# A change to a kernel

A Trainium2 kernel in raw Bass. Each change is traced through the code before it is run; then its result is given, and at the end why.

## The inputs

From the reference program:

~~~python
D_MODEL = 1024
BATCH = 1
SEQ = 512
DEPTH = 1
SSM_WIDTH = D_MODEL // 2
SSM_GROUP = 16
SSM_GROUPS = SSM_WIDTH // SSM_GROUP
SSM_STATE = 64
NSA_HEADS = 8
NSA_KV_GROUPS = 2
HEADS_PER_GROUP = NSA_HEADS // NSA_KV_GROUPS
HEAD_DIM = 64
NSA_WIDTH = NSA_HEADS * HEAD_DIM
CMP_STRIDE = 16
CMP_BLOCK = 2 * CMP_STRIDE
CMP_HIDDEN = 2 * HEAD_DIM
SEL_BLOCK = 64
SEL_TOP_K = 16
WINDOW = 512
Q_BLOCK = 128
D_FF = 4 * D_MODEL
N_MIXERS = 2
KV_WIDTH = 3 * 2 * NSA_KV_GROUPS * HEAD_DIM
IN_WIDTH = SSM_WIDTH + NSA_WIDTH + KV_WIDTH + 3 * NSA_HEADS + N_MIXERS * D_MODEL
EPS = 1e-6
NEG_INF = -1e30
FORCE_BONUS = 1e4
GRID_W = 64
CTX_LEN = 256
D_MIX = D_MODEL
ML_HEADS = 4
ML_HEAD_DIM = 128
ML_WIDTH = ML_HEADS * ML_HEAD_DIM
HG_HEADS = 4
HG_HEAD_DIM = 128
HG_WIDTH = HG_HEADS * HG_HEAD_DIM
ML_COLS = 4 * ML_WIDTH + 4 * ML_HEADS
HG_COLS = 5 * HG_WIDTH
IN_COLS = ML_COLS + HG_COLS
CONV_W = 3
D_FF_2 = 2816
ML_CHUNK = 64
HG_CHUNK = 32
N_MOD = 6
F32 = jnp.float32
def setup_inputs(seed=0):
    out = dict(first_inputs(seed))
    for name, value in second_inputs(seed + 1).items():
        if name != "x":
            out[name + "_2"] = value
    return out
def setup_inputs(seed=0):
    import zlib
    import numpy as np
    out = dict(_drawn_inputs(seed))
    spreads = {}
    factors = {'norm1_g': 6.871,
     'ssm_a_re': 200.0,
     'ssm_a_im': 67.976,
     'ssm_log_dt': 71.592,
     'ssm_b_re': 139.16,
     'ssm_b_im': 132.656,
     'ssm_c_re': 136.72,
     'ssm_c_im': 132.408,
     'ssm_b_glu': 62.05,
     'cmp_pe_k': 8.0,
     'cmp_pe_v': 2.999,
     'q_norm_g': 8.0,
     'k_norm_g': 8.0,
     'norm2_g': 3.147,
     'ctx_2': 5.391,
     'b_mod_2': 2.895,
     'norm1_w_2': 4.337,
     'mlstm_norm_w_2': 56.096,
     'hgrn_lb_logits_2': 24.356,
     'hgrn_norm_w_2': 4.666,
     'c_ctx_2': 4.317,
     'mlstm_conv_w_2': 5.318,
     'norm2_w_2': 8.0}
    for name, (base, spread) in spreads.items():
        noise = np.random.default_rng([zlib.crc32(name.encode()), seed]).standard_normal(out[name].shape)
        drawn = base * np.exp(spread * noise) if base else spread * noise
        out[name] = __import__('jax').numpy.asarray(drawn.astype(out[name].dtype))
    for name, factor in factors.items():
        out[name] = (out[name] * factor).astype(out[name].dtype)
    return out
~~~

## The kernel

This version passes the check below. Parts that the changes do not touch are left out, as marked.

~~~python
import concourse.bass as bass
from concourse import mybir
from contextlib import ExitStack
F32 = mybir.dt.float32
F32R = mybir.dt.float32r
U8 = mybir.dt.uint8
ACT = mybir.ActivationFunctionType
ALU = mybir.AluOpType
AX = mybir.AxisListType
ds = bass.ds
P = 128
T, C, D = 512, 256, 1024
S = C + T
TT, CT, DT = T // P, C // P, D // P
ST = CT + TT
EPS = 1e-6
GROUPS, GROUP, STATE = 32, 16, 64
STEP = P // GROUP
CHUNKS = T // STEP
UT = GROUPS * GROUP // P
# ... lines 21 to 26 left out
FT = FF // P
# ... lines 28 to 47 left out
TILES = (("params", 4), ("x", DT), ("u", UT), ("q", 4), ("kernel", 8), ("bt", 8), ("kv", 6), ("gates", 1),
         ("state", 4), ("v_tok", 2), ("qk_norm", 6), ("y", 4), ("o_nsa", 4), ("glu", UT), ("merge", 32),
         ("out1", DT), ("up1_0", FT // 2), ("down1_0", DT), ("up1_1", FT // 2), ("down1_1", DT),
         ("ctx", 4), ("gate_rows", 2), ("v2", 12), ("gate_cols", 1), ("hg_in", 16), ("hg", 64), ("ml", 32),
         ("out2", DT), ("up2_0", 24), ("down2_0", DT), ("up2_1", 20), ("down2_1", DT), ("final", 8))
CHUNK_OF = (("u", 2), ("q", 2), ("kv", 3), ("mod0", 8), ("cmp", 2), ("mod1", 8), ("mod2", 8), ("glu", 1),
            ("merge", 16), ("out1", 4),
            ("up1_0", 8), ("down1_0", 8), ("up1_1", 8), ("down1_1", 8), ("v2", 4), ("hg_in", 8), ("ml_in", 8),
            ("ml_o", 8), ("out2", 4), ("up2_0", 12), ("down2_0", 8), ("up2_1", 10), ("down2_1", 8))
def offsets(plan):
    at, out = 0, {}
# ... lines 59 to 62 left out
T0, C0 = offsets(TILES), offsets(CHUNK_OF)
BANKS, SLOTS = 4, 2
ARENA = 34 * 1024 - 160
(LOG_DT, DT_, AR_DT, ANGLE, TURNS, SIN_H, SIN, COS, MAG, MAG_STEP, DEN, NR, FR, FI, TMP, _1, _2, _3, _4) = range(19)
PR, PI = 20, 20 + STEP + 1
E1C, E1S, E8C, E8S = 38, 39, 40, 41
S5_TERMS = 44
TWO_PI = 6.283185307179586
TURN_A = 6.28125
TURN_B = 0.0019350051879882812
# ... lines 73 to 80 stand in the diff
SUMS = 2 * SEGS + 16
PRE_F, SUF_B, PRE_B, CTX_F = (2 * SEGS + k for k in (0, 4, 8, 10))
LEVELS = (64, 32, 16, 8, 4, 2, 1)
UNITS = 11
DIAG, PAIRS, HALVES, CONTEXT = 7, 8, 9, 10
ML_AFTER = 1, 3, 3
TINY = 1e-37
class Steps:
    def __init__(self, eng, sem):
        self.eng, self.sem, self.base, self.n = eng, sem, 0, 0
    def mark(self, ins):
        ins.then_inc(self.sem, 1)
        self.n += 1
        return self.base + self.n
    def wait(self, value):
        self.eng.wait_ge(self.sem, value)
# ... lines 97 to 104 left out
def two_block_program(nc, a, out):
    ctx = ExitStack()
    with ctx:
# ... lines 108 to 112 left out
        def sem(name):
            return ctx.enter_context(nc.semaphore(name))
# ... lines 115 to 135 left out
        hT_hi, = parts(hT_hi=(DT, T))
        hT = sb("hT", [P, DT, T])
        ring = sb("ring", [P, SLOTS, DT * 2 * P])
# ... lines 139 to 144 left out
        act_hi, act_lo, h_lo, w_hi, w_lo = parts(act_hi=(FT // 2, T), act_lo=(FT // 2, T), h_lo=(DT, T),
                                                 w_hi=(SLOTS, DT * 2 * P), w_lo=(SLOTS, DT * 2 * P))
        arena = sb("arena", [P, ARENA])
        def area(at, *shape):
            n = 1
            for k in shape:
                n *= k
            v = arena[:, at:at + n]
            names = "abcd"[:len(shape)]
            if len(shape) > 1:
                v = v.rearrange(f"p ({' '.join(names)}) -> p {' '.join(names)}",
                                **{k: s for k, s in zip(names[1:], shape[1:])})
            return v
        K = 1024
# ... lines 159 to 175 left out
        AT = 8 * K + GROUPS * (STEP + 1) * GROUP
# ... lines 177 to 192 left out
        y_ssm = area(8 * K, UT, T)
# ... lines 194 to 205 left out
        N = AT + 2 * K
        qn = area(N, 2, T)
        score = area(N + K, 2, 2, T)
        prob = area(N + 3 * K, 2, 2, T)
        probT = area(N + 5 * K, 2, 2, T)
        bias = area(N + 7 * K, 2, T)
        cscore = area(N + 8 * K, 2, NCMP)
        cprob = area(N + 8 * K + 64, 2, NCMP)
        cprobT = area(N + 8 * K + 128, 2, P)
        cbias = area(N + 8 * K + 384, 2, TT, NCMP)
        stats = area(N + 8 * K + 640, 2, 16)
        kcg = area(N + 8 * K + 672, NCMP)
# ... lines 218 to 226 stand in the diff
        relu2 = root
        ml_q = area(0, MH, T)
        hg_g = area(2 * K, MH, T)
        y_all = area(0, 2 * MH, T)
        ml_k = area(4 * K, MH, S)
        hg_q = area(7 * K, MH, T)
        hg_k = area(9 * K, MH, 2, S)
        sums = area(15 * K, MH, SUMS)
        at = 15 * K + MH * SUMS
# ... lines 236 to 240 left out
        ctx_tok = area(W2, CT, D)
# ... lines 242 to 253 left out
        at = W2 + CT * T + TT * T // 2 + 2 * TT * P
        y_tok = area(at, TT, P)
        squared = area(at + TT * P, TT, P)
        at = W2 + 6 * S
# ... lines 258 to 294 left out
        acc = banks[:BANKS]
# ... lines 296 to 301 left out
        loaded = [sem(f"chunk_loaded{i}") for i in range(SLOTS)]
        chunk_used = sem("chunk_used")
        acc_full = sem("acc_full")
        acc_out = [sem(f"acc_out{i}") for i in range(BANKS)]
        dve_step, act_step, pool_step = sem("dve_step"), sem("act_step"), sem("pool_step")
        consts = sem("consts")
        params, x_in, w_small = sem("params"), sem("x_in"), sem("w_small")
        sq_ready, sq_used = sem("sq_ready"), sem("sq_used")
        rstd_ready, h_ready = sem("rstd_ready"), sem("h_ready")
        s5_exp, s5_angle, s5_sin, s5_small, s5_bbar, pows_ready = (
            sem(n) for n in ("s5_exp", "s5_angle", "s5_sin", "s5_small", "s5_bbar", "pows_ready"))
        ca_ready, rot_ready, decay_ready = (sem(n) for n in ("ca_ready", "rot_ready", "decay_ready"))
        u_out, u_in, toep_zero, toep_in = (sem(n) for n in ("u_out", "u_in", "toep_zero", "toep_in"))
        e_swapped, z_scanned, z_swapped, xprev_ready = (sem(n) for n in ("e_swapped", "z_scanned", "z_swapped", "xprev_ready"))
        y_out, y_in, y_sum, gelu_done, yssm_ready = (sem(n) for n in ("y_out", "y_in", "y_sum", "gelu_done", "yssm_ready"))
        silu_ready, mod_full, mod_out, mod_in, mod_flipped, mod_ready = (
            sem(n) for n in ("silu_ready", "mod_full", "mod_out", "mod_in", "mod_flipped", "mod_ready"))
        mod_stored = [sem(f"mod_stored{k}") for k in range(2)]
        kv_in, blocks_ready = sem("kv_in"), sem("blocks_ready")
        hid_full, hid_ready, kc_full, kc_sq, kc_mean, kc_ready, vc_full, vc_ready = (
            sem(n) for n in ("hid_full", "hid_ready", "kc_full", "kc_sq", "kc_mean", "kc_ready", "vc_full", "vc_ready"))
        qk_sq, qk_rstd, k_normed, k_dup = (sem(n) for n in ("qk_sq", "qk_rstd", "k_normed", "k_dup"))
        qn_ready, score_full, cscore_full, score_ready, prob_ready, cprob_ready = (
            sem(n) for n in ("qn_ready", "score_full", "cscore_full", "score_ready", "prob_ready", "cprob_ready"))
# ... lines 326 to 331 stand in the diff
        ctx_in, h_scaled = sem("ctx_in"), sem("h_scaled")
        g16_ready, rows_in, neg_ready, ln_ready, rows_ready, max_out, cols_ready = (
            sem(n) for n in ("g16_ready", "rows_in", "neg_ready", "ln_ready", "rows_ready", "max_out", "cols_ready"))
        lb_logit, lb_sig, lb_ready, same_ready, ones_ready = (
            sem(n) for n in ("lb_logit", "lb_sig", "lb_ready", "same_ready", "ones_ready"))
        z_ctx, z_ready, f_ready, logf_ready, sums_ready, sums_kept = (
            sem(n) for n in ("z_ctx", "z_ready", "f_ready", "logf_ready", "sums_ready", "sums_kept"))
        diff_ready, exp_ready, kq_ready, hg_o, hg_rstd, hg_y, hg_flipped, hg_done = (
            sem(n) for n in ("diff_ready", "exp_ready", "kq_ready", "hg_o", "hg_rstd", "hg_y", "hg_flipped", "hg_done"))
        max_in, qk_conv, qk_ready, gap_ready, w_ready, p_ready, p_masked, ml_o, ml_h, ml_rstd, ml_y = (
            sem(n) for n in ("max_in", "qk_conv", "qk_ready", "gap_ready", "w_ready", "p_ready", "p_masked", "ml_o",
                             "ml_h", "ml_rstd", "ml_y"))
        conv_ready, silu2_ready, gated_ready, gated_hi_ready, act2_ready = (
            sem(n) for n in ("conv_ready", "silu2_ready", "gated_ready", "gated_hi_ready", "act2_ready"))
        keys_ready = sem("keys_ready")
        out_ready = sem("out_ready")
        def rows(at, name, src, tile=0):
# ... lines 349 to 383 left out
        def value(part):
            return part.bitcast(F32)
# ... lines 386 to 390 left out
        def full(eng, t, more=0):
            eng.wait_ge(acc_full, t + 1 + more)
        def copied(eng, t, more=0):
            eng.wait_ge(acc_out[t % BANKS], t // BANKS + 1 + more)
        def out_of(t, ins):
            ins.then_inc(acc_out[t % BANKS], 1)
        cells = iter(range(2, 24))
        def free(eng, place, n=1):
            cell = tick[:, next(cells)].unsqueeze(1)
            (eng.copy(cell, zero[:]) if eng is nc.scalar else eng.memset(cell, 0.0)).then_inc(place, n)
# ... lines 401 to 403 left out
        def _(sp):
            skipped = [0]
            def load(n, *pairs, i=0, per=0, split=None):
                if split is not None:
                    sp.wait_ge(split_ready, split + 1 + i * per)
                elif n >= SLOTS or per:
                    sp.wait_ge(chunk_used, n - SLOTS + 1 - skipped[0] + i * per)
                for dst, src in pairs:
                    sp.dma_start(dst, src).then_inc(loaded[n % SLOTS], 16)
            def columns(n, w, at, width, **kw):
                dst = ring[:, n % SLOTS, 0:DT * width].rearrange("p (k n) -> p k n", n=width)
                src = w[:, at:at + width] if isinstance(at, int) else w[:, ds(at, width)]
                src = src.rearrange("(k p) n -> p k n", p=P)
                half = DT // 2
                load(n, (dst[:, :half], src[:, :half]), (dst[:, half:], src[:, half:]), **kw)
            x_v = a["x"][0].rearrange("(t p) c -> p t c", p=P)
            for t in range(TT):
                sp.dma_start(x_tok[:, t], x_v[:, t]).then_inc(x_in, 16)
            w_in = a["w_in"][0]
            width = 2 * P
            for n in range(7):
                columns(n, w_in, n * width, width)
            def modulation(g):
                with sp.Fori(0, 4) as i:
                    for k in range(2):
                        columns(C0[f"mod{g}"] + k, a["w_mod_2"][0], i * (2 * width) + (8 * g + k) * width, width, i=i, per=2)
            modulation(0)
            for n in range(2):
                w1 = (a["cmp_wk1"], a["cmp_wv1"])[n][0].rearrange("(k p) n -> p k n", p=P)
                c = C0["cmp"] + n
                dst = ring[:, c % SLOTS, :].rearrange("p (k n) -> p k n", n=P)
                load(c, (dst[:, 0:8], w1[:, 0:8]), (dst[:, 8:16], w1[:, 8:16]))
            modulation(1)
            modulation(2)
            g = C0["glu"]
            w_glu = a["ssm_w_glu"][0].rearrange("(k p) n -> p k n", p=P)
# ... lines 440 to 463 stand in the diff
                with sp.Fori(0, 2) as i:
                    for k in range(4):
                        w = a["w_down"][0][h * FF // 2 + k % 2 * D:h * FF // 2 + (k % 2 + 1) * D, :]
                        columns(n + k, w, i * (2 * width) + k // 2 * width, width, i=i, per=4, split=q + k - 2)
            skipped[0] += SPLITS1 - 1
            w_in2 = a["w_in_2"][0]
            hg_at = mgate_at + 4 * MH
            for m, at in enumerate((hg_at + 3 * MH * P, 2 * MH * P)):
                for k in range(2):
                    n = C0["v2"] + 2 * m + k
                    dst = ring[:, n % SLOTS, :].rearrange("p (k n) -> p k n", k=DT // 2)
                    src = w_in2[k * D // 2:(k + 1) * D // 2, at:at + MH * P].rearrange("(k p) n -> p k n", p=P)
                    load(n, (dst[:, 0:2], src[:, 0:2]), (dst[:, 2:4], src[:, 2:4]),
                         split=SPLITS1 - SLOTS + k if m == 0 else None)
            def pairs(n, w, ats, i, per, split=None):
                dst = ring[:, n % SLOTS, :].rearrange("p (m k n) -> p m k n", m=2, k=DT)
                load(n, *[(dst[:, m], w[:, ds(at, P)].rearrange("(k p) n -> p k n", p=P)) for m, at in enumerate(ats)],
                     i=i, per=per, split=split)
            with sp.Fori(0, MH) as i:
                for k, (m0, m1) in enumerate(((0, 1), (2, 4))):
# ... lines 484 to 487 left out
            with sp.Fori(0, MH) as i:
                for k in range(2):
                    n = C0["ml_o"] + k
                    dst = ring[:, n % SLOTS, 0:DT // 2 * P].rearrange("p (k n) -> p k n", n=P)
# ... lines 492 to 494 left out
            for h, width2 in enumerate(F2_HALF):
# ... lines 496 to 508 left out
                with sp.Fori(0, 2) as i:
                    for k in range(4):
                        dst = ring[:, (n + k) % SLOTS, 0:width2 * P].rearrange("p (k n) -> p k n", n=P)
                        src = a["w_down_2"][0][rows2, ds(i * (4 * P) + k * P, P)].rearrange("(k p) n -> p k n", p=P)
                        half = width2 // 2
                        load(n + k, (dst[:, :half], src[:, :half]), (dst[:, half:], src[:, half:]), i=i, per=4,
                             split=q + k - 2)
            out_v = out[0].rearrange("(t p) c -> p t c", p=P)
            for t in range(TT):
                for k in range(2):
                    copied(sp, T0["final"] + 2 * t + k)
                sp.dma_start(out_v[:, t], out_tok[:, t]).then_inc(stored, 16)
            sp.wait_ge(stored, 16 * TT)
        @block.gpsimd
        def _(pool):
# ... lines 524 to 527 left out
            pool.memset(mean_d[:], 1.0 / D).then_inc(consts, 1)
# ... lines 529 to 593 left out
            pool.wait_ge(merged_ready, 2)
# ... lines 595 to 616 left out
            with pool.Fori(0, MH) as i:
                pool.wait_ge(sums_kept, i + 2)
                for u, m in enumerate(LEVELS):
                    full(pool, unit_tiles(u - 2)[0] if u >= 2 else unit_tiles(CONTEXT - u)[1] - 16, 16 * i)
                    def split(x):
# ... lines 622 to 651 left out
            def low(n, q, more=0):
                pool.wait_ge(hi_ready, q + 1 + more)
                pool.tensor_tensor(w_lo[:, n % SLOTS, :], ring[:, n % SLOTS, :], value(w_hi[:, n % SLOTS, :]), ALU.subtract)\
                    .then_inc(split_ready, 1)
            for k in range(2):
                low(C0["up2_0"] + k, SPLITS1 + k)
            for h, width2 in enumerate(F2_HALF):
# ... lines 659 to 663 left out
                def gated_low(i, j):
                    pool.wait_ge(gated_hi_ready, done + 2 * i + j + 1)
                    pool.tensor_tensor(act_lo[:, ds(2 * i + j, 1), :], gated[:, j].unsqueeze(1),
                                       value(act_hi[:, ds(2 * i + j, 1), :]), ALU.subtract).then_inc(act2_ready, 1)
# ... lines 668 to 694 left out
        def _(pe):
            def claim(t, more=0):
                if t >= BANKS:
                    pe.wait_ge(acc_out[t % BANKS], t // BANKS + more)
            def arrived(n, more=0):
                pe.wait_ge(loaded[n % SLOTS], 32 * (n // SLOTS + 1) + 32 * more)
# ... lines 701 to 704 left out
            def mean_square(ready, used, n):
                for k in range(DT):
                    pe.wait_ge(sq_ready, ready + k + 1)
                    pe.matmul(stat[:, 0:n], mean_d[:], sq[:, k % 2, 0:n], start=k == 0, stop=k == DT - 1)\
                      .then_inc(sq_used, 1)
            def linear(t, n, src, tiles=2, kt=DT, i=0, tile_rounds=0, slot_rounds=0, wait=None):
                arrived(n, i * slot_rounds)
                w = slot(n, kt)
                for m in range(tiles):
                    claim(t + m, i * tile_rounds)
                    for k in range(kt):
                        if wait is not None and m == 0:
                            pe.wait_ge(h_ready, wait + k + 1)
                        ins = pe.matmul(acc[(t + m) % BANKS][:], w[:, k, m * P:(m + 1) * P], src[:, k, :],
                                        start=k == 0, stop=k == kt - 1)
                        if m == 0 and k == 0 and n:
                            ins.then_inc(chunk_used, 1)
                    ins.then_inc(acc_full, 1)
# ... lines 723 to 729 left out
            ins.then_inc(acc_full, 1)
            for m in range(4):
                ins = flip(acc[1][:, 99 * m:99 * (m + 1)], frows[0:99, m, :], 99)
            ins.then_inc(acc_full, 1)
            for k in range(2):
                for m in range(UT):
                    ins = flip(acc[2 + k][:, m * P:(m + 1) * P], cn[:, k, m, :])
                ins.then_inc(acc_full, 1)
            pe.wait_ge(x_in, 16 * TT)
            for c in range(DT):
# ... lines 740 to 743 left out
                ins.then_inc(acc_full, 1)
            mean_square(0, 0, T)
            def projections(name, chunks, start):
                for n in range(chunks):
                    linear(T0[name] + 2 * n, C0[name] + n, hT, wait=start if n == 0 else None)
# ... lines 749 to 751 left out
            for m in range(8):
# ... lines 753 to 757 left out
                ins.then_inc(acc_full, 1)
            pe.wait_ge(pows_ready, 1)
            for m in range(8):
# ... lines 761 to 765 left out
                ins.then_inc(acc_full, 1)
# ... lines 767 to 774 left out
            ins.then_inc(acc_full, 1)
# ... lines 776 to 778 left out
            for m in range(4):
# ... lines 780 to 786 left out
                ins.then_inc(acc_full, 1)
            pe.wait_ge(silu_ready, 2)
            def modulation(g):
                with pe.Fori(0, 4) as i:
                    for k in range(2):
# ... lines 792 to 795 left out
                        for kt in range(DT):
                            ins = pe.matmul(mod_banks[k][0:2, 0:2 * P], silu_c[:, kt, :], w[:, kt, :],
                                            start=kt == 0, stop=kt == DT - 1)
                            if kt == 0:
                                ins.then_inc(chunk_used, 1)
                        ins.then_inc(mod_full, 1)
            modulation(0)
            for kind in range(2):
# ... lines 804 to 806 left out
                for k in range(CMP_BLOCK // 2):
# ... lines 808 to 810 left out
                    if k == 0:
                        ins.then_inc(chunk_used, 1)
                ins.then_inc(hid_full, 1)
            for m in range(2):
# ... lines 815 to 819 left out
                ins.then_inc(acc_full, 1)
            modulation(1)
            for m in range(6):
# ... lines 823 to 825 left out
                pe.matmul(acc[t % BANKS][:], mean_hd[:], sq[:, m % 2, :], start=True, stop=True).then_inc(acc_full, 1)
# ... lines 827 to 839 left out
            for m in range(4):
# ... lines 841 to 847 left out
                ins.then_inc(acc_full, 1)
# ... lines 849 to 893 left out
            for c in range(4):
                t = T0["o_nsa"] + c
                claim(t)
                for m in range(TT):
                    ins = flip(acc[t % BANKS][:, m * P:(m + 1) * P], o_tok[:, m, c * P:(c + 1) * P])
                ins.then_inc(acc_full, 1)
            pe.wait_ge(gelu_done, UT)
            linear(T0["glu"], C0["glu"], gelu_y, tiles=UT, kt=UT)
# ... lines 902 to 927 stand in the diff
                        ins = pe.matmul(out, u[:, n % SLOTS, cols], v[:, k, :],
                                        start=start and k == w[0][0] and m == 0, stop=stop and k == w[-1][0] and m == 2)
# ... lines 930 to 947 stand in the diff
                    for c in range(4):
                        pe.wait_ge(split_ready, q + c + 1 + 4 * i)
                        for m in range(2):
                            b = t + c // 2 * 2 + m
                            if c % 2 == 0:
                                claim(b, i)
                            w = [(k + c % 2 * DT, slice((2 * k + m) * P, (2 * k + m + 1) * P)) for k in range(DT)]
                            ins = product(acc[b % BANKS][:], w, (act_hi, act_lo), n + c, i, m == 0, c % 2 == 0, c % 2 == 1)
                            if c % 2:
                                ins.then_inc(acc_full, 1)
# ... lines 958 to 960 left out
            for c in range(4):
                t = T0["ctx"] + c
                claim(t)
# ... lines 964 to 967 left out
                ins.then_inc(acc_full, 1)
# ... lines 969 to 972 left out
            pe.wait_ge(h_ready, 4 * DT)
            for m, src in enumerate((hT, hcT)):
# ... lines 975 to 979 left out
                ins.then_inc(acc_full, 1)
            for m in range(2):
                n = C0["v2"] + 2 * m
                arrived(n)
                for b in range(ST):
                    t = T0["v2"] + ST * m + b
                    claim(t)
                    for k in range(DT):
# ... lines 988 to 992 left out
                        if (b, k) in ((0, 0), (ST - 1, DT // 2)):
                            ins.then_inc(chunk_used, 1)
                    ins.then_inc(acc_full, 1)
# ... lines 996 to 1005 left out
            ins.then_inc(acc_full, 1)
            with pe.Fori(0, MH) as i:
                t = T0["hg_in"]
                for c in range(2):
# ... lines 1010 to 1012 left out
                    for m in range(2):
                        b = t + 2 * c + m
                        claim(b, i)
                        for k in range(DT):
                            ins = pe.matmul(acc[b % BANKS][:], w[:, m, k, :], hT[:, k, :], start=k == 0, stop=k == DT - 1)
                            if m == 0 and k == 0:
                                ins.then_inc(chunk_used, 1)
                        ins.then_inc(acc_full, 1)
# ... lines 1021 to 1029 left out
            with pe.Fori(0, MH) as i:
                def ml_project(m):
# ... lines 1032 to 1038 left out
                    for k in range(DT):
                        ins = pe.matmul(acc[b % BANKS][:, 0:cols], w[:, k, :], src[:, k, :],
                                        start=k == 0, stop=k == DT - 1)
                        if m < 2 and k == 0:
                            ins.then_inc(chunk_used, 1)
                    ins.then_inc(acc_full, 1)
                for u in range(UNITS):
# ... lines 1046 to 1051 left out
                    for s in range(TT):
# ... lines 1053 to 1057 left out
                        elif u == HALVES:
# ... lines 1059 to 1061 left out
                            if s % 2:
                                ins.then_inc(acc_full, 1)
                        else:
# ... lines 1065 to 1067 left out
                            if d:
                                ins.then_inc(acc_full, 1)
                    if u <= PAIRS:
                        ins.then_inc(acc_full, 1)
# ... lines 1072 to 1098 left out
            with pe.Fori(0, MH) as i:
                t = T0["ml"]
                pe.wait_ge(keys_ready, i + 1)
                for s in range(ST):
                    b = t + s
                    claim(b, 2 * i)
                    pe.matmul(acc[b % BANKS][:], keys[:, s * P:(s + 1) * P], qc[:, ds(i, 1), :].rearrange("p o n -> p (o n)"),
                              start=True, stop=True).then_inc(acc_full, 1)
# ... lines 1107 to 1120 left out
                for c in range(2):
# ... lines 1122 to 1124 left out
                    for k in range(DT // 2):
                        ins = pe.matmul(acc[(t + 6) % BANKS][:], w[:, k, :], hT[:, c * DT // 2 + k, :],
                                        start=c == 0 and k == 0, stop=c == 1 and k == DT // 2 - 1)
                        if k == 0:
                            ins.then_inc(chunk_used, 1)
                ins.then_inc(acc_full, 1)
# ... lines 1131 to 1134 left out
                ins.then_inc(acc_full, 1)
# ... lines 1136 to 1139 left out
            pe.wait_ge(h_ready, 5 * DT)
            for h, width2 in enumerate(F2_HALF):
                n, q, t = C0[f"up2_{h}"], SPLIT0[f"up2_{h}"], T0[f"up2_{h}"]
                with pe.Fori(0, width2 // 2) as i:
                    for c in range(2):
                        pe.wait_ge(split_ready, q + c + 1 + 2 * i)
                        for m in range(2):
# ... lines 1147 to 1149 left out
                            product(acc[b % BANKS][:], w, (hT_hi, h_lo), n + c, i, m == 0, True, True).then_inc(acc_full, 1)
# ... lines 1151 to 1153 left out
                def down(c, i, rows, counts):
                    ins = product(acc[(t + c) % BANKS][:], rows, (act_hi, act_lo), n + c, i, counts,
                                  rows[0] == w[0], rows[-1] == w[-1])
                    if rows[-1] == w[-1]:
                        ins.then_inc(acc_full, 1)
                def chunk(c, i):
                    pe.wait_ge(split_ready, q + c + 1 + 4 * i)
# ... lines 1161 to 1178 left out
            for t in range(TT):
                for k in range(2):
# ... lines 1181 to 1184 left out
                    ins.then_inc(acc_full, 1)
        @block.scalar
        def _(sc):
# ... lines 1188 to 1196 left out
            for dst, src in param_loads:
                sc.dma_start(dst, src).then_inc(params, 16)
            for dst, src in small_loads:
                sc.dma_start(dst, src).then_inc(w_small, 16)
# ... lines 1201 to 1256 left out
            def modulation(g):
                with sc.Fori(0, 4) as i:
                    for k in range(2):
# ... lines 1260 to 1262 left out
                        sc.copy(mod_rows[:, k], mod_banks[k][0:2, 0:2 * P]).then_inc(mod_out, 1)
# ... lines 1264 to 1299 left out
            sc.copy(vc[0:NCMP].rearrange("p g n -> p (g n)"), banks[6][0:NCMP, 0:P]).then_inc(vc_ready, 1)
# ... lines 1301 to 1309 left out
            with sc.Fori(0, KVG) as gi:
# ... lines 1311 to 1322 left out
                for n in range(QUERIES):
# ... lines 1324 to 1328 left out
                        sc.wait_ge(o_full, gi * QUERIES + n - 1)
                    sc.copy(cprobT[0:NCMP, n % 2, :], banks[3][0:NCMP, 0:P])
                    sc.copy(probT[:, n % 2, 1, 0:w], banks[6][:, 0:w]).then_inc(pt_out, 1)
                sc.wait_ge(o_full, gi * QUERIES + QUERIES)
            for k in range(2):
                sc.wait_ge(mod_stored[k], 16 + 16 * 12)
            for m in range(UT):
# ... lines 1336 to 1364 stand in the diff
            inverse_root(rstd[:], stat[:]).then_inc(rstd_ready, 1)
# ... lines 1366 to 1372 stand in the diff
                    for k in range(4):
                        full(sc, t + k, 4 * i)
                        sc.wait_ge(act_ready, 4 * i + FT // 2 * h + k + 1)
                        out_of(t + k, sc.activation(relu[:, k % 2, :], acc[(t + k) % BANKS][:], ACT.Relu))
                        copied(sc, t + k, i)
                        sc.activation(act_hi[:, ds(4 * i + k, 1), :], relu[:, k % 2, :].unsqueeze(1), ACT.Square)\
                          .then_inc(act_hi_ready, 1)
                        if k % 2:
                            high(n + 2 + k // 2, q + 2 + k // 2, 2 * i, i, free=True)
                n, q = C0[f"down1_{h}"], SPLIT0[f"down1_{h}"]
                if h == 0:
                    with sc.Fori(0, 2) as i:
                        for k in range(2, 6):
                            high(n + k, q + k, 4 * i, 2 * i)
                else:
                    for k in range(2, 8):
                        high(n + k, q + k)
            sc.wait_ge(lb_logit, 1)
            sc.activation(lb[:, 0], lb[:, 2], ACT.Sigmoid, scale=-1.0).then_inc(lb_sig, 1)
            sc.activation(lb[:, 1], lb[:, 2], ACT.Sigmoid).then_inc(lb_sig, 1)
# ... lines 1393 to 1405 left out
            def shifted(dst, shift, col, scaled):
                for c in range(DT):
                    sc.wait_ge(h_scaled, scaled + c + 1)
                    sc.activation(dst[:, c, :], dst[:, c, :], ACT.Identity, bias=mod[:, shift * DT + c, col:col + 1])\
                      .then_inc(h_ready, 1)
# ... lines 1411 to 1434 left out
            sc.copy(gcol.rearrange("p d b h -> p (d b h)"), acc[t % BANKS][:, 0:n]).then_inc(cols_ready, 1)
# ... lines 1436 to 1441 left out
            with sc.Fori(0, MH) as i:
# ... lines 1443 to 1465 left out
                sc.copy(sums[:, ds(i, 1), :], sums1.unsqueeze(1)).then_inc(sums_kept, 1)
            sc.wait_ge(sums_kept, MH + 1)
            with sc.Fori(0, MH) as i:
# ... lines 1469 to 1476 left out
                def decay(dst, x, bias=None, sign=1):
                    dst = dst.rearrange("p (a n) -> p a n", n=P) if len(dst.shape) == 2 else dst
# ... lines 1479 to 1517 left out
                for u in range(2, DIAG):
                    exps(u)
                    for m in range(3):
                        if ML_AFTER[m] == u - 1:
                            b = ml_tile(m)
                            full(sc, b, 16 * i)
                            dst = (ml_q[:, ds(i, 1), :], ml_k[:, ds(i, 1), C:], ml_k[:, ds(i, 1), 0:C])[m]
# ... lines 1525 to 1635 left out
        def _(ve):
            step = Steps(ve, dve_step)
            def product(out, x, y):
                return ve.tensor_tensor(out, x, y, ALU.mult)
# ... lines 1640 to 1724 left out
            ve.tensor_tensor(vbar, t0, t1, ALU.subtract).then_inc(s5_bbar, 1)
# ... lines 1726 to 1802 left out
            ve.tensor_tensor(xprev[:, :, 1:], xprev[:, :, 1:], z1[:, :, 0:n], ALU.subtract).then_inc(xprev_ready, 1)
# ... lines 1804 to 1887 left out
                    ve.wait_ge(pt_full, gi * QUERIES + n + 1)
                    ve.tensor_copy(probT[:, n % 2, 0, 0:w], banks[5][:, 0:w]).then_inc(cpt_out, 1)
                combine(QUERIES - 1, weighed)
                step.leave(KVG)
            ve.wait_ge(y_in, 32)
            for m in range(UT):
# ... lines 1894 to 1916 stand in the diff
                        x = xT[:, ds(4 * i + k, 1), :].rearrange("p a n -> p (a n)")
                        if gain is None:
                            out_of(t, ve.tensor_tensor(x, acc[t % BANKS][:], x, ALU.add))
                        else:
                            out_of(t, ve.scalar_tensor_tensor(x, acc[t % BANKS][:], mod[:, ds(gain * DT + k + 4 * i, 1), 0],
                                                              x, ALU.mult, ALU.add))
            def residual_done(name):
# ... lines 1924 to 1937 stand in the diff
                  .then_inc(h_new_ready, 1)
# ... lines 1939 to 1945 stand in the diff
                with ve.Fori(0, 4) as i:
                    step.enter(i, 4)
                    for k in range(4):
                        copied(ve, t + k, i)
                        step(product(relu2[:, k % 2, :], relu[:, k % 2, :], relu[:, k % 2, :]))
                        ve.wait_ge(act_hi_ready, FT // 2 * h + 4 * i + k + 1)
                        ve.tensor_tensor(act_lo[:, ds(4 * i + k, 1), :], relu2[:, k % 2, :].unsqueeze(1),
                                         value(act_hi[:, ds(4 * i + k, 1), :]), ALU.subtract).then_inc(act_ready, 1)
                        if k % 2:
                            low(n + 2 + k // 2, q + 2 + k // 2, 2 * i)
                    step.leave(4)
                n, q, t = C0[f"down1_{h}"], SPLIT0[f"down1_{h}"], T0[f"down1_{h}"]
                def round_(i, splits):
                    for m in range(2):
                        for k in range(2 * m, 2 * m + 2):
                            if k + 2 < splits:
                                low(n + 2 + k, q + 2 + k, 4 * i)
# ... lines 1963 to 1980 left out
            ve.tensor_tensor(lb[:, 2], logits[:, :, 1], logits[:, :, 0], ALU.subtract).then_inc(lb_logit, 1)
# ... lines 1982 to 2045 left out
            def convolve(chains, done):
                rounds = []
                for chain, (out, src, rows_, col, first) in enumerate(chains):
                    taps = [4] + [k for k in range(TAPS) if k != 4 and (rows_ > 1 or k // 3 == 1)]
                    for n, k in enumerate(taps[1 - first:]):
# ... lines 2051 to 2053 left out
                        ys, xs = slice(max(0, -dy), rows_ - max(0, dy)), slice(max(0, -dx), w - max(0, dx))
# ... lines 2055 to 2237 left out
~~~

## The check

Each version is built for the chip and then run in the instruction-level simulator with its race detector on. The run must end, and the outputs must be finite and agree with the reference within bounds. A version can fail by a data race, a semaphore race, a deadlock, NaN or inf, wrong values, a read of memory that it has not written, or a refusal by the build. The simulator fills memory that was never written with NaN and refuses most reads of bytes that still belong to an earlier tile.

## Change 1, to the kernel above

~~~diff
--- before.py
+++ after.py
@@ -73,8 +73,8 @@
 TURN_C = TWO_PI - TURN_A - TURN_B
 ROUND = 12582912.0
 ATT_STEPS = 136
-SPLITS1 = 32
-SPLIT0 = {name: C0[name] - C0["up1_0"] for name in ("up1_0", "down1_0", "up1_1", "down1_1")}
+SPLITS1 = C0["v2"] - C0["merge"]
+SPLIT0 = {name: C0[name] - C0["merge"] for name in ("merge", "out1", "up1_0", "down1_0", "up1_1", "down1_1")}
 SPLIT0.update((name, C0[name] - C0["up2_0"] + SPLITS1) for name in ("up2_0", "down2_0", "up2_1", "down2_1"))
 F2_HALF = (12, 10)
 SEGS = (P + 1) * ST
@@ -218,9 +218,13 @@
         kkg = area(N + 9 * K, 2, T)
         o_tok = area(6 * K, TT, HEADS * HD)
         y_nsa = area(4 * K, 4, T)
-        merged = area(N, DT, T)
-        sig = area(N + 4 * K, 2, T)
-        prod = area(N + 5 * K, 2, 2, T)
+        merged = area(0, DT, T)
+        sig = area(12 * K, 2, T)
+        prod = area(28 * K, 2, T)
+        mix_hi, mix_lo = h_lo, hT_hi
+        ssm_hi, ssm_lo = act_lo[:, 10:10 + UT], act_lo[:, 0:UT]
+        nsa_hi, nsa_lo = act_lo[:, 4:8], act_hi[:, 8:12]
+        merged_hi, merged_lo = h_lo, act_hi[:, 0:DT]
         h_new = area(8 * K, DT, T)
         assert FT * T + DT * T + 2 * SLOTS * DT * 2 * P == 28 * K
         relu = area(28 * K, 2, T)
@@ -326,6 +330,8 @@
         pt_full, pt_out, cpt_out, o_full, o_ready = (sem(n) for n in ("pt_full", "pt_out", "cpt_out", "o_full", "o_ready"))
         merged_ready, x1_ready, act_hi_ready, act_ready = (
             sem(n) for n in ("merged_ready", "x1_ready", "act_hi_ready", "act_ready"))
+        mix_hi_ready, mix_ready, nsa_hi_ready, merged_hi_ready, merged_parts = (
+            sem(n) for n in ("mix_hi_ready", "mix_ready", "nsa_hi_ready", "merged_hi_ready", "merged_parts"))
         h_new_ready, h_hi_ready = sem("h_new_ready"), sem("h_hi_ready")
         hi_ready, split_ready, split_used = sem("hi_ready"), sem("split_ready"), sem("split_used")
         stored = sem("stored")
@@ -440,24 +446,28 @@
             dst = ring[:, g % SLOTS, :].rearrange("p (k n) -> p k n", k=UT)
             load(g, (dst[:, 0:2], w_glu[:, 0:2]), (dst[:, 2:4], w_glu[:, 2:4]))
             gates_at = gate_at + 3 * HEADS
-            with sp.Fori(0, DT) as i:
-                for m, w in enumerate((a["w_proj_ssm"], a["w_proj_nsa"])):
-                    n = C0["merge"] + m
-                    dst = ring[:, n % SLOTS, 0:12 * P].rearrange("p (k n) -> p k n", n=P)
-                    load(n, (dst[:, 0:DT], w_in[:, ds(i * P + gates_at + m * D, P)].rearrange("(k p) n -> p k n", p=P)),
-                         (dst[:, DT:], w[0][:, ds(i * P, P)].rearrange("(k p) n -> p k n", p=P)), i=i, per=2)
-            def whole(name, w, chunks):
+            def mixer(m, i, split=None):
+                n = C0["merge"] + m
+                dst = ring[:, n % SLOTS, 0:12 * P].rearrange("p (k n) -> p k n", n=P)
+                load(n, (dst[:, 0:DT], w_in[:, ds(i * P + gates_at + m * D, P)].rearrange("(k p) n -> p k n", p=P)),
+                     (dst[:, DT:], (a["w_proj_ssm"], a["w_proj_nsa"])[m][0][:, ds(i * P, P)].rearrange("(k p) n -> p k n", p=P)),
+                     i=i, per=2, split=split)
+            with sp.Fori(0, 1) as i:
+                for m in range(2):
+                    mixer(m, i)
+            with sp.Fori(1, DT) as i:
+                for m in range(2):
+                    mixer(m, i, split=m - 2)
+            def whole(name, w, chunks, split=None):
                 with sp.Fori(0, chunks // 2) as i:
                     for k in range(2):
-                        columns(C0[name] + k, w, i * (2 * width) + k * width, width, i=i, per=2)
-            whole("out1", a["w_out"][0], 4)
+                        columns(C0[name] + k, w, i * (2 * width) + k * width, width, i=i, per=2,
+                                split=None if split is None else split + k - 2)
+            whole("out1", a["w_out"][0], 4, SPLIT0["out1"])
             for h in range(2):
                 n, q = C0[f"up1_{h}"], SPLIT0[f"up1_{h}"]
                 w = a["w_up"][0][:, h * FF // 2:(h + 1) * FF // 2]
-                if h == 0:
-                    for k in range(2):
-                        columns(n + k, w, k * width, width)
-                with sp.Fori(1 - h, 4) as i:
+                with sp.Fori(0, 4) as i:
                     for k in range(2):
                         columns(n + k, w, i * (2 * width) + k * width, width, i=i, per=2, split=q + k - 2)
                 n, q = C0[f"down1_{h}"], SPLIT0[f"down1_{h}"]
@@ -902,26 +912,6 @@
             pe.wait_ge(yssm_ready, UT)
             for c in range(4):
                 copied(pe, T0["o_nsa"] + c)
-            with pe.Fori(0, DT) as i:
-                for m in range(2):
-                    n = C0["merge"] + m
-                    arrived(n, i)
-                    w = ring[:, n % SLOTS, 0:12 * P].rearrange("p (k n) -> p k n", n=P)
-                    for j, (at, kt, src) in enumerate(((0, DT, hT), (DT, 4, (y_ssm, y_nsa)[m]))):
-                        t = T0["merge"] + 2 * m + j
-                        claim(t, i)
-                        for k in range(kt):
-                            ins = pe.matmul(acc[t % BANKS][:], w[:, at + k, :], src[:, k, :], start=k == 0, stop=k == kt - 1)
-                            if j == 0 and k == 0:
-                                ins.then_inc(chunk_used, 1)
-                        ins.then_inc(acc_full, 1)
-            def looped(name, src, rounds):
-                with pe.Fori(0, rounds) as i:
-                    for k in range(2):
-                        linear(T0[name] + 2 * k, C0[name] + k, src, i=i, tile_rounds=1, slot_rounds=1)
-            pe.wait_ge(merged_ready, DT + 1)
-            looped("out1", merged, 2)
-            mean_square(DT + 6, DT, T)
             def product(out, w, x, n, more, q, start, stop):
                 for k, cols in w:
                     for m, (u, v) in enumerate(((w_hi, x[0]), (w_hi, x[1]), (w_lo, x[0]))):
@@ -930,18 +920,38 @@
                         if q and k == w[0][0] and m == 0:
                             ins.then_inc(split_used, 1)
                 return ins
-            for h in range(2):
-                n, q, t = C0[f"up1_{h}"], SPLIT0[f"up1_{h}"], T0[f"up1_{h}"]
-                with pe.Fori(0, 4) as i:
+            pe.wait_ge(mix_ready, 1 + UT)
+            with pe.Fori(0, DT) as i:
+                for m in range(2):
+                    n = C0["merge"] + m
+                    pe.wait_ge(split_ready, m + 1 + 2 * i)
+                    ys = ((ssm_hi, ssm_lo), (nsa_hi, nsa_lo))[m]
+                    for j, (at, kt, x) in enumerate(((0, DT, (mix_hi, mix_lo)), (DT, 4, ys))):
+                        t = T0["merge"] + 2 * m + j
+                        claim(t, i)
+                        w = [(k, slice((at + k) * P, (at + k + 1) * P)) for k in range(kt)]
+                        product(acc[t % BANKS][:], w, x, n, i, j == 0, True, True).then_inc(acc_full, 1)
+            def wide(name, x, rounds):
+                n, q, t = C0[name], SPLIT0[name], T0[name]
+                with pe.Fori(0, rounds) as i:
                     for c in range(2):
                         pe.wait_ge(split_ready, q + c + 1 + 2 * i)
                         for m in range(2):
                             b = t + 2 * c + m
                             claim(b, i)
-                            if h == 0 and c == 0 and m == 0:
-                                pe.wait_ge(h_ready, 2 * DT)
                             w = [(k, slice((2 * k + m) * P, (2 * k + m + 1) * P)) for k in range(DT)]
-                            product(acc[b % BANKS][:], w, (hT_hi, h_lo), n + c, i, m == 0, True, True).then_inc(acc_full, 1)
+                            product(acc[b % BANKS][:], w, x, n + c, i, m == 0, True, True).then_inc(acc_full, 1)
+            pe.wait_ge(merged_parts, DT)
+            wide("out1", (merged_hi, merged_lo), 2)
+            mean_square(DT + 6, DT, T)
+            def looped(name, src, rounds):
+                with pe.Fori(0, rounds) as i:
+                    for k in range(2):
+                        linear(T0[name] + 2 * k, C0[name] + k, src, i=i, tile_rounds=1, slot_rounds=1)
+            for h in range(2):
+                if h == 0:
+                    pe.wait_ge(h_ready, 2 * DT)
+                wide(f"up1_{h}", (hT_hi, h_lo), 4)
                 n, q, t = C0[f"down1_{h}"], SPLIT0[f"down1_{h}"], T0[f"down1_{h}"]
                 pe.wait_ge(act_ready, 2 + (h + 1) * FT // 2)
                 with pe.Fori(0, 2) as i:
@@ -1336,29 +1346,40 @@
                 sc.wait_ge(y_sum, m + 1)
                 sc.activation(gelu_y[:, m, :].rearrange("p (j s) -> p s j", s=STEP), yT[:, m], ACT.Gelu_apprx_tanh)\
                   .then_inc(gelu_done, 1)
+            sc.copy(mix_hi[:], hT[:]).then_inc(mix_hi_ready, 1)
             for c in range(4):
                 t = T0["o_nsa"] + c
                 full(sc, t)
-                out_of(t, sc.copy(y_nsa[:, c, :], acc[t % BANKS][:]))
+                sc.copy(nsa_hi[:, c, :], acc[t % BANKS][:]).then_inc(nsa_hi_ready, 1)
             sc.wait_ge(gelu_done, UT)
             for m in range(UT):
                 t = T0["glu"] + m
                 full(sc, t)
                 out_of(t, sc.activation(yT[:, m].rearrange("p s j -> p (s j)"), acc[t % BANKS][:], ACT.Sigmoid,
                                         bias=vcol("ssm_b_glu", m)))
-            with sc.Fori(0, DT) as i:
-                sc.wait_ge(merged_ready, i + 1)
-                for m in range(2):
-                    t = T0["merge"] + 2 * m
-                    full(sc, t, 4 * i)
-                    out_of(t, sc.activation(sig[:, m, :], acc[t % BANKS][:], ACT.Sigmoid))
             def high(n, q, more=0, slots=0, free=False):
                 sc.wait_ge(loaded[n % SLOTS], 32 * (n // SLOTS + 1) + 32 * slots)
                 if not free:
                     sc.wait_ge(split_used, q + more)
                 sc.copy(w_hi[:, n % SLOTS, :], ring[:, n % SLOTS, :]).then_inc(hi_ready, 1)
+            n = C0["merge"]
+            high(n, 0, free=True)
+            for m in range(UT):
+                sc.wait_ge(yssm_ready, m + 1)
+                sc.copy(ssm_hi[:, m, :], y_ssm[:, m, :]).then_inc(mix_hi_ready, 1)
+            with sc.Fori(0, DT) as i:
+                for m in range(2):
+                    high(n + 1 + m, 1 + m, 2 * i, i)
+                    t = T0["merge"] + 2 * m
+                    full(sc, t, 4 * i)
+                    sc.wait_ge(merged_ready, i + 1)
+                    out_of(t, sc.activation(sig[:, m, :], acc[t % BANKS][:], ACT.Sigmoid))
             sc.wait_ge(merged_ready, DT + 1)
-            high(C0["up1_0"], 0, free=True)
+            for c in range(DT):
+                sc.copy(merged_hi[:, c, :], merged[:, c, :]).then_inc(merged_hi_ready, 1)
+            for k in range(1, 4):
+                high(C0["out1"] + k, SPLIT0["out1"] + k)
+            high(C0["up1_0"], SPLIT0["up1_0"])
             sc.wait_ge(x1_ready, 1)
             squares(xT, T, DT)
             sc.wait_ge(sq_used, 2 * DT)
@@ -1366,7 +1387,7 @@
             for c in range(DT):
                 sc.wait_ge(h_new_ready, c + 1)
                 sc.copy(hT_hi[:, c, :], h_new[:, c, :]).then_inc(h_hi_ready, 1)
-            high(C0["up1_0"] + 1, 1, free=True)
+            high(C0["up1_0"] + 1, SPLIT0["up1_0"] + 1, free=True)
             for h in range(2):
                 n, q, t = C0[f"up1_{h}"], SPLIT0[f"up1_{h}"], T0[f"up1_{h}"]
                 with sc.Fori(0, 4) as i:
@@ -1894,23 +1915,46 @@
                 y = yT[:, m].rearrange("p s j -> p (s j)")
                 ve.scalar_tensor_tensor(y, y_us[:, m].rearrange("p s j -> p (s j)"), vcol("ssm_d", m), y, ALU.mult, ALU.add)\
                   .then_inc(y_sum, 1)
+            ve.wait_ge(mix_hi_ready, 1)
+            ve.tensor_tensor(mix_lo[:], hT[:], value(mix_hi[:]), ALU.subtract).then_inc(mix_ready, 1)
+            for c in range(4):
+                t = T0["o_nsa"] + c
+                ve.wait_ge(nsa_hi_ready, c + 1)
+                out_of(t, ve.tensor_tensor(nsa_lo[:, c, :], acc[t % BANKS][:], value(nsa_hi[:, c, :]), ALU.subtract))
             for m in range(UT):
                 copied(ve, T0["glu"] + m)
                 product(y_ssm[:, m, :], gelu_y[:, m, :], yT[:, m].rearrange("p s j -> p (s j)")).then_inc(yssm_ready, 1)
+            for m in range(UT):
+                ve.wait_ge(mix_hi_ready, m + 2)
+                ve.tensor_tensor(ssm_lo[:, m, :], y_ssm[:, m, :], value(ssm_hi[:, m, :]), ALU.subtract).then_inc(mix_ready, 1)
+            def low(n, q, more=0):
+                ve.wait_ge(hi_ready, q + 1 + more)
+                ve.tensor_tensor(w_lo[:, n % SLOTS, :], ring[:, n % SLOTS, :], value(w_hi[:, n % SLOTS, :]), ALU.subtract)\
+                  .then_inc(split_ready, 1)
+            free(ve, chunk_used)
             free(ve, merged_ready)
+            n = C0["merge"]
+            low(n, 0)
             with ve.Fori(0, DT) as i:
-                ve.wait_ge(merged_ready, i + 1)
                 for m in range(2):
+                    low(n + 1 + m, 1 + m, 2 * i)
                     t = T0["merge"] + 2 * m + 1
                     copied(ve, t - 1, i)
                     full(ve, t, 4 * i)
-                    out_of(t, product(prod[:, 0, m, :], sig[:, m, :], acc[t % BANKS][:]))
+                    ve.wait_ge(merged_ready, i + 1)
+                    out_of(t, product(prod[:, m, :], sig[:, m, :], acc[t % BANKS][:]))
                 for m in range(2):
                     copied(ve, T0["merge"] + 2 * m + 1, i)
-                ve.tensor_tensor(merged[:, ds(i, 1), :], prod[:, 0, 0:1, :], prod[:, 0, 1:2, :], ALU.add)\
+                ve.tensor_tensor(merged[:, ds(i, 1), :], prod[:, 0:1, :], prod[:, 1:2, :], ALU.add)\
                   .then_inc(merged_ready, 1)
-            def residual(name, rounds, gain=None):
-                with ve.Fori(0, rounds) as i:
+            for c in range(DT):
+                ve.wait_ge(merged_hi_ready, c + 1)
+                ve.tensor_tensor(merged_lo[:, c, :], merged[:, c, :], value(merged_hi[:, c, :]), ALU.subtract)\
+                  .then_inc(merged_parts, 1)
+            for k in range(1, 3):
+                low(C0["out1"] + k, SPLIT0["out1"] + k)
+            def residual(name, rounds, gain=None, first=0):
+                with ve.Fori(first, rounds) as i:
                     for k in range(4):
                         t = T0[name] + k
                         full(ve, t, 4 * i)
@@ -1924,14 +1968,11 @@
                 for k in range(BANKS):
                     copied(ve, T0[name] + DT - BANKS + k)
                 ve.memset(tick[:, 1:2], 0.0).then_inc(x1_ready, 1)
-            def low(n, q, more=0):
-                ve.wait_ge(hi_ready, q + 1 + more)
-                ve.tensor_tensor(w_lo[:, n % SLOTS, :], ring[:, n % SLOTS, :], value(w_hi[:, n % SLOTS, :]), ALU.subtract)\
-                  .then_inc(split_ready, 1)
-            residual("out1", 2)
+            residual("out1", 1)
+            low(C0["out1"] + 3, SPLIT0["out1"] + 3)
+            residual("out1", 2, first=1)
             residual_done("out1")
-            free(ve, chunk_used)
-            low(C0["up1_0"], 0)
+            low(C0["up1_0"], SPLIT0["up1_0"])
             ve.wait_ge(rstd_ready, 2)
             for c in range(DT):
                 ve.scalar_tensor_tensor(h_new[:, c, :], xT[:, c, :], vcol("norm2_g", c), rstd[:], ALU.mult, ALU.mult)\
@@ -1939,7 +1980,7 @@
             for c in range(DT):
                 ve.wait_ge(h_hi_ready, c + 1)
                 ve.tensor_tensor(h_lo[:, c, :], h_new[:, c, :], value(hT_hi[:, c, :]), ALU.subtract).then_inc(h_ready, 1)
-            low(C0["up1_0"] + 1, 1)
+            low(C0["up1_0"] + 1, SPLIT0["up1_0"] + 1)
             free(ve, act_ready, 2)
             for h in range(2):
                 n, q, t = C0[f"up1_{h}"], SPLIT0[f"up1_{h}"], T0[f"up1_{h}"]
~~~

### Trace

1. Hunks in order.
- Constants: `SPLITS1` and `SPLIT0` now start at "merge".
- Areas: `merged` to 0, `sig` to 12K, `prod` to 28K with one buffer; `mix_*`, `ssm_*`, `nsa_*`, `merged_*` name slices of the parts.
- Five new semaphores.
- SP: merge, out1 and all up1_0 loads after merge trip 0 wait on `split_ready`.
- PE: merge and out1 become three-term products; `wide` is shared with up1.
- Scalar: copies to `mix_hi`, `nsa_hi`, `ssm_hi`, `merged_hi`, and `high` for merge and out1.
- Vector: the matching subtractions and `low` calls; `free(ve, chunk_used)` moves earlier; `residual` is split in two.

2. Numbers. C0: glu 33, merge 34, out1 50, up1_0 54, down1_0 62, up1_1 70, down1_1 78, v2 86. `SPLITS1` = 52; SPLIT0: merge 0, out1 16, up1_0 20. Chunk n has split index n-34, and since 34 is even, slot parity matches.

3. SP waits. Chunk 34 waits `chunk_used` >= 33. PE skips chunk 0 and increments for 1..33, so glu's first matmul meets it and slot 0 (chunk 32) is free. Chunk 35 needs 34. PE no longer increments for merge; `free(ve, chunk_used)` comes after `copied(ve, T0["glu"] + m)`, hence after all glu matmuls. Could that increment substitute for a PE one? No: it follows the 33rd. Slot 1 is then free.

4. Split loads. Trip 1, m=0 (chunk 36): -2+1+2 = 1, the low of chunk 34. Trip 4, m=1: 8, chunk 43 over chunk 41 (index 7). Trip 7, m=1: 14, chunk 49 over 47 (index 13). out1 chunk 50: 15, over chunk 48 (index 14). up1_0 chunk 54: 19, over 52 (index 18). `low` waits for `hi_ready`, so both ring readers have finished. These are exact.

5. Does `skipped` still fit v2? It is 51. Chunk 88 waits for 88-1-51 = 36; the count before v2 is 34, so two v2 increments are required. Formerly it was 56 against 54, again two. The offset holds.

6. Scalar `high` in merge. `high(n + 1 + m, 1 + m, 2 * i, i)`: trip 0 chunk 35 waits loaded[1] >= 576 and `split_used` >= 1. Trip 7, m=1 is chunk 50: loaded[0] >= 32*(18+1)+224 = 832 = 32*26, correct for its 26th load of slot 0; `split_used` >= 16. `product` increments once per chunk, since only j == 0 passes q true. Count s means index s-1 has started, and PE completes in order, so index s-2 is finished and the `w_hi` slot may be overwritten. `w_lo` follows through `hi_ready`.

7. Can merge's start hang? PE needs `mix_ready` 5 and `split_ready` 1. Scalar order: gelu, mix_hi, nsa_hi, glu sigmoids, high(34), ssm_hi. Vector order: y_sum, mix_lo, nsa_lo, y_ssm products, ssm_lo, free, low(34). Glu's claim needs the `nsa_lo` release, which needs `nsa_hi_ready`, which needs nothing from glu. Nothing in that chain points back.

8. A middle trip, i=3. Scalar high(7) waits for 7: PE started index 6, which needs split_ready 7 from vector trip 2, m=1. PE index 6 claims banks released by sigmoid and product m=0 of trip 2, both before high(6)/low(6) in their queues. Index 7 needs low(7) and the m=1 banks of trip 2. Scalar then waits `merged_ready` 4, produced by vector trip 2. Progress is certain. That wait also protects `sig`, as the previous products precede the add.

9. out1. Index 16 was prepared by trip 7, m=1. PE waits `merged_parts` 8; scalar waits `merged_ready` 9, copies, then high(17) waits for 17, PE having started 16. high(18) waits for 18, low(18) follows. PE index 18 claims the bank of out1 tile 4 and needs tiles 0..3 released: `residual("out1", 1)` does so before `low(... + 3)`. high(19) waits for 19, that start; then low(19), PE index 19, high(20) at 20. The split of `residual` is what avoids a cycle. `Fori(1, 2)` reads tiles 4..7 with `full(t, 4)`.

10. high(21) is `free=True`; slot 1 held index 19. It follows the h_new work, which follows `x1_ready`, after every out1 tile was copied. Its w_hi and w_lo users have completed. In up1, trip i still waits `split_ready` q+c+1+2i; the `h_ready` 16 wait stands before the loop.

11. Memory. The assert gives 16K+4K+8K = 28K; taking parts in their listed order over the arena: act_hi 0..8K, act_lo 8K..16K, h_lo 16K..20K, w_hi 20K..24K, w_lo 24K..28K (the helper is left out). `merged_lo` lies on `merged`, `ssm_lo` on `y_ssm`: same-index subtractions in place after `merged_hi_ready`/`mix_hi_ready`. `nsa_hi` 10K..12K, `nsa_lo` 4K..6K, `sig` 12K..13K, `ssm_hi` 13K..15K, merged 0..4K are disjoint. `prod` at 28K shares with `relu`, used later.

12. Is `mix_lo = hT_hi` safe? It is written after `mix_hi_ready` 1, so scalar has read hT. If it lies on hT, the operation is in place and hT has no later reader in the merge; the projections finished before attention. The separate `h_new` fits that layout.

13. mix_hi and w_hi overwrite score, prob, probT, stats (15.5K..24.5K). Scalar waited `o_full` for the last query, and `y_sum` comes after vector's last `combine`. The places of `gelu_y`, `yT` and `y_us` are left out; an overlap of 10K..15K with yT or gelu_y cannot be decided. `merged_hi` over `mix_hi` waits `merged_ready` 9, after all merge tiles were drained.

14. Banks and operands. For o_nsa, vector reads the bank after `nsa_hi_ready`, so scalar is finished; the release then orders PE. The Trainium skill's PSUM page names two engines on one bank and quadrant together as a collision; this semaphore prevents it. Each subtraction has at most one PSUM input. Does `high` copy unwritten ring bytes? Merge fills 1536 of 2048 columns, but earlier modulation and glu chunks filled both slots.

15. Pool's `wait_ge(merged_ready, 2)` keeps its meaning: seed plus first trip. What it writes is left out; persistent data must avoid the 28K..29K of `relu` and the parts anyway.

16. Forecast. Counts, slot reuse and the out1 interleave all close. The riskiest new access is `mix_lo` over `hT_hi`, closed by `ve.wait_ge(mix_hi_ready, 1)`; remaining doubt is the unseen placement of yT and gelu_y. The version is expected to pass.

Verdict before the run: it passes the check (chance of passing: 76 in 100).

### Result

The version passed the check.

## Why change 1 passed

A near version deadlocked:

~~~text
DeadlockException: Deadlock detected!
simulate(): machine quiescent with 43 timeline(s) still parked — deadlock:
  core 0 I-1038: parked on SemWait { wait: SyncWait { sync_type: semaphore, id: 175, ant_name: Some("x1_ready"), wait_mode: sem_ge_imm, wait_value: Some(2), wait_reg: None }, receive_overhead_ns: 35 }
  core 0 I-10906: parked on SemWait { wait: SyncWait { sync_type: semaphore, id: 186, ant_name: Some("split_ready"), wait_mode: sem_ge_reg, wait_value: None, wait_reg: Some("SP_tmp_290") }, receive_overhead_ns: 0 }
[cut]
~~~

From that version to this one:

~~~diff
--- before.py
+++ after.py
@@ -1952,8 +1952,8 @@
                 ve.tensor_tensor(merged_lo[:, c, :], merged[:, c, :], value(merged_hi[:, c, :]), ALU.subtract)\
                   .then_inc(merged_parts, 1)
-            for k in range(1, 4):
+            for k in range(1, 3):
                 low(C0["out1"] + k, SPLIT0["out1"] + k)
-            def residual(name, rounds, gain=None):
-                with ve.Fori(0, rounds) as i:
+            def residual(name, rounds, gain=None, first=0):
+                with ve.Fori(first, rounds) as i:
                     for k in range(4):
                         t = T0[name] + k
@@ -1969,5 +1969,7 @@
                     copied(ve, T0[name] + DT - BANKS + k)
                 ve.memset(tick[:, 1:2], 0.0).then_inc(x1_ready, 1)
-            residual("out1", 2)
+            residual("out1", 1)
+            low(C0["out1"] + 3, SPLIT0["out1"] + 3)
+            residual("out1", 2, first=1)
             residual_done("out1")
             low(C0["up1_0"], SPLIT0["up1_0"])
~~~

The easiest place to break is the Vector order in out1. Split index 19 is `C0["out1"] + 3`. Its `low` needs `hi_ready` 20, and Scalar's `high` first waits for `split_used` 19, which PE gives when it starts index 18. Before that start, PE claims the bank of out1 tile 4, which is the bank of tile 0. Only `residual("out1", ...)` releases tile 0.

The near version ran `for k in range(1, 4):`, so Vector sat in `low` for index 19 before any residual. Vector waited on Scalar, Scalar on PE, and PE on Vector. Here `range(1, 3)` stops at index 18, and `residual("out1", 1)` frees tiles 0 to 3 before `low(C0["out1"] + 3, ...)`.

The message fits. `split_ready` would stop at 19, while the SP load of the second up1_0 chunk needs 20; that is likely the parked `SP_tmp_290` wait. `x1_ready` is raised only by `residual_done`, behind the stuck `low`, so the wait for 2 in I-1038 cannot end either. The message does not print the three-engine cycle. It follows from the code's waits and the in-order issue of each engine.

The trace in hindsight. Step 9 decided it: it found the bank claim of index 18 and said the split `residual` avoids a cycle. Its semaphore counts recompute correctly, as do those of steps 2 to 8. It overstates one need: index 18 writes only tiles 4 and 5, so it needs tiles 0 and 1 released, and its start needs only tile 0; tiles 2 and 3 are needed by index 19. Step 13 is false in "score, prob, probT, stats (15.5K..24.5K)": `stats` ends at 22.5K + 672 elements, and it is `kkg` that reaches 24.5K. The ordering argument still covers it.

Steps 11, 12, 13 and 15 rested partly on left-out lines: the layout of `parts`, the place of hT, `yT` and `gelu_y`, and what Pool writes. The simulator pass settles those doubts for the checked run only. On a chip this is not run.

To carry over. When a weight split running ahead shares an in-order engine with the code that drains PSUM banks, trace the last chunk's split back through its slot-reuse wait to the bank claim. Check that the drain which frees that bank is issued before the split.
